# A change to a kernel

A Trainium2 kernel in raw Bass. Each change is traced through the code before it is run; then its result is given, and at the end why.

## The inputs

From the reference program:

~~~python
D_MODEL = 2048
BATCH = 1
SEQ = 512
DEPTH = 2
DEC_BATCH = 8
DEC_SEQ = 4
PAST_LEN = 1024
PAGE_SIZE = 128
N_A_LAYERS = DEPTH // 2
N_B_LAYERS = DEPTH - N_A_LAYERS
D_RNN = (D_MODEL * 5) // 4
LRU_BLOCK = 256
N_LRU_BLOCKS = D_RNN // LRU_BLOCK
CONV_W = 4
LRU_C = 8.0
HEAD_DIM = 128
N_HEADS = D_MODEL // HEAD_DIM
KV_HEADS = 4
GROUP = N_HEADS // KV_HEADS
ATT_WIDTH = N_HEADS * HEAD_DIM
KV_WIDTH = KV_HEADS * HEAD_DIM
Q_BLOCK = 128
LOGIT_BIAS_INIT = -8.0
EPS = 1e-6
kernel_name = "yoco_rglru_stickbreaking_step"
~~~

The reference program's inputs, by name, type and shape:

~~~text
x_prompt: float32 [1, 512, 2048]
x_sample: float32 [8, 4, 2048]
cache_k: float32 [80, 128, 4, 128]
cache_v: float32 [80, 128, 4, 128]
state_conv: float32 [8, 1, 3, 2560]
state_h: float32 [8, 1, 2560]
page_table: int32 [8, 8]
g_pre: float32 [2, 2048]
g_post: float32 [2, 2048]
a_w_in: float32 [1, 2048, 5120]
a_conv_w: float32 [1, 4, 2560]
a_conv_b: float32 [1, 2560]
a_w_r: float32 [1, 10, 256, 256]
a_b_r: float32 [1, 2560]
a_w_i: float32 [1, 10, 256, 256]
a_b_i: float32 [1, 2560]
a_lambda: float32 [1, 2560]
a_w_out: float32 [1, 2560, 2048]
kv_norm: float32 [2048]
w_k: float32 [2048, 512]
w_v: float32 [2048, 512]
b_w_in: float32 [1, 2048, 4096]
b_logit: float32 [1, 16]
b_w_out: float32 [1, 2048, 2048]
~~~

## The kernel

This version passes the check below. Parts that the changes do not touch are left out, as marked.

~~~python
from contextlib import ExitStack
import concourse.bass as bass
from concourse import mybir
F32 = mybir.dt.float32
F32R = mybir.dt.float32r
BF16 = mybir.dt.bfloat16
I32 = mybir.dt.int32
ALU = mybir.AluOpType
ACT = mybir.ActivationFunctionType
P = 128
D = 2048
KD = D // P
# ... lines 13 to 16 left out
HALF = TOK // 2
RNN = 2560
KR = RNN // P
# ... lines 20 to 25 left out
NH, NKV, GRP = 16, 4, 4
# ... lines 27 to 36 left out
G_PRE0, G_PRE1, G_POST0, G_POST1, G_KV = range(5)
# ... lines 38 to 44 left out
B_FULL, B_SPLIT = KD - 6, 6
# ... lines 46 to 51 left out
E_FULL, E_SPLIT = KD - 6, 6
EH0 = E0 + 2 * E_FULL
H_UNITS = 4 * E_SPLIT
UNITS = EH0 + H_UNITS
# ... lines 56 to 58 left out
SQ3 = B_FULL + 2 * B_SPLIT
SE0 = SD0 + 2 * NKV + 2 * NH
SH0 = SE0 + E_FULL
RESIDUAL_AT = [2 * E_SPLIT + 2 + o * 9 // KD for o in range(KD)]
# ... lines 63 to 80 left out
        self.eng, self.sem, self.origin, self.local = eng, sem, 0, 0
    def done(self, ins):
        ins.then_inc(self.sem, 1)
        self.local += 1
        self.eng.wait_ge(self.sem, self.origin + self.local)
# ... lines 86 to 91 left out
def build(nc, a, out):
    ctx = ExitStack()
    with ctx:
        def sem(name):
            return ctx.enter_context(nc.semaphore(name))
# ... lines 97 to 107 left out
        Y, Y_AT = sb("Y", [P, KR, TOK])
        raw, _ = sb("raw", [P, 2, UT, P])
        WS, _ = sb("WS", [P, 2, 2, UT, P], F32R)
        GW, GW_AT = sb("GW", [P, 2, 2, BLK])
        GWS, GWS_AT = sb("GWS", [P, 2, 2, 2, BLK], F32R)
        T, T_AT = sb("T", [P, 12, 572])
        RS, _ = sb("RS", [P, TOK])
        CH, CH_AT = sb("CH", [P, KR, CROWS])
        C8, _ = sb("C8", [P, 2, KR])
        SM, _ = sb("SM", [P, 8, KR])
        GN, _ = sb("GN", [P, KD, 5])
        SO, SO_AT = sb("SO", [P, KR, SCOLS])
        IDN, _ = sb("IDN", [P, P])
        ONE, _ = sb("ONE", [P, P])
        TRI, _ = sb("TRI", [P, 2, P], F32R)
        HIDE, _ = sb("HIDE", [P, 2 * P], BF16)
        IDR, _ = sb("IDR", [P, P], BF16)
        BIAS, _ = sb("BIAS", [P, NH])
        QS, _ = sb("QS", [P, NH * NS + GRP * NT])
        KST, _ = sb("KST", [P, NKV, NS])
        VST, _ = sb("VST", [P, KVW])
        PT, _ = sb("PT", [1, NB * NPAGE], I32)
        KVP = [sb("KVP0", [P, 4, SEQ], F32R, offset=GWS_AT)[0], sb("KVP1", [P, 4, SEQ], F32R, offset=Y_AT + KD * TOK * 4)[0]]
        KPG = [sb("KPG0", [P, 4, KVW], offset=GWS_AT)[0], sb("KPG1", [P, 4, KVW], offset=U_AT + 2 * KD * TOK * 4)[0]]
        VPG, _ = sb("VPG", [P, 4, KVW], offset=U_AT + 2 * KD * TOK * 4 + 4 * KVW * 4)
        KPT, _ = sb("KPT", [P, 4, KVW], offset=Y_AT + KD * TOK * 4)
        WPT, _ = sb("WPT", [P, 2, SEQ], offset=GW_AT)
        RUN, _ = sb("RUN", [P, SEQ], offset=CH_AT)
        NEW, _ = sb("NEW", [P, KR * SCOLS], offset=SO_AT)
        YO, _ = sb("YO", [P, 3, D], offset=U_AT)
# ... lines 138 to 141 left out
        WSX, _ = sb("WSX", [P, 2, 2, UT, P], F32R, offset=U_AT + 32 * TOK * 4)
        NRM, _ = sb("NRM", [P, 3, TOK], offset=U_AT + 32 * TOK * 4)
        SSQ, _ = sb("SSQ", [P, 4, 5])
        RT, _ = sb("RT", [P, 5, 5])
# ... lines 146 to 149 left out
        PS = ctx.enter_context(nc.psum_tensor("PS", [P, 2, 2, 512], F32))
# ... lines 151 to 156 left out
        x_back = [sem(f"x_back{n}") for n in range(4)]
# ... lines 158 to 177 left out
        q_high = sem("q_high")
        q_low = sem("q_low")
        sgb_ready = sem("sgb_ready")
        silu_done = sem("silu_done")
        qk_done = sem("qk_done")
        z_abs = sem("z_abs")
        z_out = sem("z_out")
        l_ready = sem("l_ready")
        sp_ready = sem("sp_ready")
        logs_ready = sem("logs_ready")
        sp_high = sem("sp_high")
        sp_low = sem("sp_low")
        later_done = sem("later_done")
        arg_ready = sem("arg_ready")
        rest_done = sem("rest_done")
        at_exp = sem("at_exp")
        at_high = sem("at_high")
        at_low = sem("at_low")
        pv_done = sem("pv_done")
        o_out = sem("o_out")
# ... lines 198 to 203 stand in the diff
        half_in = [sem("half_in0"), sem("half_in1")]
        keys_in = [sem("keys_in0"), sem("keys_in1")]
        values_in = sem("values_in")
        last_values_in = sem("last_values_in")
        kp_t = sem("kp_t")
        kp_even = sem("kp_even")
        kp_odd = sem("kp_odd")
        kp_used = sem("kp_used")
        d_mask = sem("d_mask")
        d_cleared = sem("d_cleared")
        d_rows = sem("d_rows")
        d_rows_t = sem("d_rows_t")
        d_consts = sem("d_consts")
        d_z = sem("d_z")
        d_zout = sem("d_zout")
        d_l = sem("d_l")
        d_scan = sem("d_scan")
        d_arg = sem("d_arg")
        d_exp = sem("d_exp")
        d_at = sem("d_at")
# ... lines 224 to 241 left out
        unit_done = sem("unit_done")
        strip_out = sem("strip_out")
# ... lines 244 to 252 left out
        x_sq = sem("x_sq")
# ... lines 254 to 302 left out
        HALF_COLS = (0, P, HALF - P)
        def half(h):
            return slice(h * HALF, (h + 1) * HALF)
        def split_strip(v):
            hs = v // 2
            return hs, E_FULL + hs % E_SPLIT, hs // E_SPLIT
        def b_strip(v):
            hs = v // 3
            return hs, B_FULL + hs % B_SPLIT, hs // B_SPLIT
# ... lines 312 to 335 left out
        def _(sp):
# ... lines 337 to 343 left out
            def load_unit(m, slot, src, tiles=UT, reused=True):
                if reused:
                    sp.wait_ge(w_low, m - 1)
                sp.dma_start(raw[:, slot, 0:tiles, :], src).then_inc(unit_in[slot], 16)
# ... lines 348 to 371 left out
            sp.dma_start(BIAS[:], a["b_logit"].to_broadcast([P, NH])).then_inc(bias_in, 16)
# ... lines 373 to 388 left out
            def reload(h, o):
# ... lines 390 to 392 left out
                sp.dma_start(T[:, o % 4, half(h)], xT[o][:, half(h)]).then_inc((x_back, x_back2)[h][o % 4], 16)
# ... lines 394 to 429 left out
            for o in range(KD):
                sp.wait_ge(x1_sum[0], o + 1)
                sp.wait_ge(x1_sum[1], o + 1)
                sp.dma_start(x1T[o], Y[:, o, :]).then_inc(x1_kept, 16)
# ... lines 434 to 481 left out
            with sp.Fori(1, E_FULL // 2) as i:
                load_pair_e(i)
            def reload_half(h, o):
                n = KD * h + o
                sp.wait_ge(x1_kept, 16 * KD)
                if n >= 4:
                    sp.wait_ge(y_sum, n - 3)
                else:
                    sp.wait_ge(d_out, 1)
                sp.dma_start(T[:, o % 4, half(h)], x1T[o][:, half(h)]).then_inc(x_back[o % 4], 16)
            for v in range(H_UNITS):
                hs, o, h = split_strip(v)
                u = v % 2
                if v >= 4:
                    sp.wait_ge(w_low, EH0 + v - 3)
                elif v < 2:
                    sp.wait_ge(w_low, EH0 + v - 1)
# ... lines 499 to 501 left out
                if v == 2 * E_SPLIT:
# ... lines 503 to 521 left out
        def _(pool):
# ... lines 523 to 543 left out
            def fold(of, m, slot, gain):
                pool.wait_ge(unit_in[slot], of * 8 + 16 * (m // 2 + 1 - RING2))
                g = GN[:, slot * UT:(slot + 1) * UT, gain:gain + 1].to_broadcast([P, UT, P])
                pool.tensor_tensor(raw[:, slot], raw[:, slot], g, ALU.mult).then_inc(w_fold, 1)
            def fold_first(n):
# ... lines 549 to 553 left out
                g = GN[:, n % 2 * UT:(n % 2 + 1) * UT, G_KV:G_KV + 1].to_broadcast([P, UT, P])
                pool.tensor_tensor(half_raw(v), half_raw(v), g, ALU.mult).then_inc(w_fold, 1)
            def add_square(n, par, norm_no, first):
                pool.wait_ge(x_sq, n + 1)
# ... lines 558 to 562 left out
                else:
                    pool.wait_ge(sq_sum, n)
                    ins = pool.tensor_tensor(T[:, 6, 0:TOK], T[:, 6, 0:TOK], sq, ALU.add)
# ... lines 566 to 580 left out
            def add_half_square(hs):
                cols = half(hs // B_SPLIT)
                pool.wait_ge(x_sq, B_FULL + hs + 1)
                pool.wait_ge(sq_sum, B_FULL + hs)
                pool.tensor_tensor(T[:, 6, cols], T[:, 6, cols], T[:, 4 + hs % 2, cols], ALU.add).then_inc(sq_sum, 1)
            for hs in range(2 * B_SPLIT - 2):
                if hs != B_SPLIT - 1:
                    add_half_square(hs)
# ... lines 589 to 618 left out
            for n in range(2):
                add_square(SQ3 + n, n, 3, n == 0)
            with pool.Fori(1, E_FULL // 2) as i:
                for n in range(2):
                    add_square(i * 2 + (SQ3 + n), n, 3, False)
# ... lines 624 to 627 left out
            for hs in range(2 * E_SPLIT):
                if hs % E_SPLIT == E_SPLIT - 1:
                    continue
                n = SQ3 + E_FULL + hs
                cols = half(hs // E_SPLIT)
                pool.wait_ge(x_sq, n + 1)
                pool.wait_ge(sq_sum, n)
                pool.tensor_tensor(T[:, 6, cols], T[:, 6, cols], T[:, 4 + hs % 2, cols], ALU.add).then_inc(sq_sum, 1)
# ... lines 636 to 638 left out
        def _(pe):
# ... lines 640 to 643 left out
            def unit(m, slot, s, tiles, hi_of, lo_of, first, last, wait_tile=None, at_tile=None):
                pe.wait_ge(w_low, m + 1)
                for c, kt in enumerate(tiles):
# ... lines 647 to 650 left out
                    for h in range(2):
                        cols = slice(h * HALF, (h + 1) * HALF)
                        ins = three_pass(PS[:, s % 2, h, 0:HALF], WS[:, slot, 0, c, :], WS[:, slot, 1, c, :],
                                         U[:, hi_of(kt), cols], U[:, lo_of(kt), cols],
                                         first and c == 0, last and c == len(tiles) - 1)
                ins.then_inc(unit_done, 1)
# ... lines 657 to 664 left out
            for t in range(KD):
                ins = pe.transpose(PS[:, 1, 0, t * 5:(t + 1) * 5], grow[:, t * P:(t + 1) * P], IDN[0:5, 0:5])
# ... lines 667 to 684 left out
            def first_tile(kt, strips=(0, 1)):
# ... lines 686 to 692 left out
                for s in strips:
                    for h in range(2):
                        cols = slice(h * HALF, (h + 1) * HALF)
                        ins = three_pass(PS[:, s, h, 0:HALF], w[:, s, 0, kt % UT, :], w[:, s, 1, kt % UT, :],
                                         U[:, kt, cols], U[:, KD + kt, cols], kt == 0, kt == KD - 1)
                    if kt % UT == UT - 1:
                        ins.then_inc(unit_done, 1)
# ... lines 700 to 712 left out
            def norm_sums(k, acc):
                for h in range(2):
                    ins = pe.matmul(Z[:, 0, h, 0:HALF], ONE[:], acc[:, h * HALF:(h + 1) * HALF], start=True, stop=True)
                ins.then_inc(ms_done, 1)
            def block_a(i, first):
                for s in range(2 if first else 0, 4):
                    pe.wait_ge(strip_out, i * 4 + (s - 1))
# ... lines 720 to 725 left out
                for o in range(2):
                    for g in range(2):
# ... lines 728 to 730 left out
                        for k in range(2):
                            for h in range(2):
                                cols = slice(h * HALF, (h + 1) * HALF)
                                ins = three_pass(Z[:, g, h, 0:HALF], GWS[:, 0, g, k, o * P:(o + 1) * P],
# ... lines 735 to 740 left out
            def pair_b(i, at_end=None):
                for s in range(2):
                    pe.wait_ge(strip_out, i * 2 + (SB0 + s - 1))
# ... lines 744 to 752 left out
            for n, (s, u) in enumerate(B_FIRST):
                if u == 0:
                    pe.wait_ge(strip_out, SB0 + s - 1)
# ... lines 756 to 768 left out
            def half_unit_b(v):
                hs, o, h = b_strip(v)
                u = v % 3
                pe.wait_ge(w_low, BH0 + v + 1)
                if u == 0:
                    pe.wait_ge(strip_out, SBH0 + hs - 1)
                parts = half_parts(v)
                for c in range(B_TILES[u]):
                    kt = u * UT + c
                    ins = three_pass(PS[:, o % 2, h, 0:HALF], parts[:, 0, c, :], parts[:, 1, c, :],
                                     U[:, y_slot(kt, 0), half(h)], U[:, y_slot(kt, 1), half(h)], kt == 0, kt == KR - 1)
                ins.then_inc(unit_done, 1)
            def token_sums(z, h, last, squares):
                for n, row in enumerate((6, 4 + last)):
                    if n:
                        pe.wait_ge(x_sq, squares)
                    for t, c in enumerate(HALF_COLS):
                        ins = pe.matmul(z[:, t:t + 1], T[:, row, h * HALF + c:h * HALF + c + P], ONE[:, 0:1],
# ... lines 787 to 795 left out
            def first_spread(h):
                pe.wait_ge(diag_ready, 2 + h)
                pe.matmul(Z[:, 1, 1, 0:HALF], ONE[:], T[:, 7, half(h)], start=True, stop=True).then_inc(ms_done, 1)
            def square_sum(h, o):
                pe.wait_ge(x1_sq[h], o + 1)
                pe.matmul(Z[:, 0, h, 0:HALF], ONE[:], T[:, 4 + o % 2, half(h)], start=o == 0, stop=o == KD - 1,
# ... lines 802 to 810 left out
            def first_head(h, kt, s):
# ... lines 812 to 814 left out
                return three_pass(PS[:, s, h, 0:HALF], parts[:, 0, c, :], parts[:, 1, c, :], U[:, x_hi(kt), half(h)],
                                  U[:, x_lo(kt), half(h)], kt == 0, kt == KD - 1)
# ... lines 817 to 832 left out
            for kt in range(KD):
                for s in range(2):
                    if kt == 0:
                        pe.wait_ge(strip_out, SD0 - 1 + s)
                    ins = first_head(1, kt, s)
                    if kt % UT == UT - 1:
                        ins.then_inc(unit_done, 1)
# ... lines 840 to 887 left out
            def turn_kv(k, which):
                if k == 0:
                    pe.wait_ge(kv_scaled, which + 1)
                else:
                    pe.wait_ge(strip_out, SD0 + HEAD_STRIPS * k + which + 1)
# ... lines 893 to 989 left out
            def new_scores():
                pe.wait_ge(strip_out, SD0 + HEAD_STRIPS * NKV)
# ... lines 992 to 1024 left out
            for n in range(4, D_UNITS):
# ... lines 1026 to 1029 left out
                if n % 2 == 0:
                    pe.wait_ge(strip_out, SD0 + n // 2 - 1)
# ... lines 1032 to 1042 left out
            def first_half(u, h, at_tile=None):
                pe.wait_ge(w_low, E0 + u + 1)
                if u == 0:
                    if h == 0:
                        pe.wait_ge(strip_out, SE0 - 1)
                    else:
                        pe.wait_ge(y2_new, 1)
                cols = slice(h * HALF, (h + 1) * HALF)
                for c in range(UT):
# ... lines 1052 to 1055 left out
                    ins = three_pass(PS[:, 0, h, 0:HALF], WS[:, u, 0, c, :], WS[:, u, 1, c, :], U[:, x_hi(kt), cols],
                                     U[:, x_lo(kt), cols], kt == 0, kt == KD - 1)
                if h == 1:
                    ins.then_inc(unit_done, 1)
            weights_turn(NHALF - 1)
            sums_turn(0)
            first_half(0, 0, lambda c: values(NHALF - 1) if c == 5 else None)
            first_half(1, 0, lambda c: sums_turn(1) if c == 4 else None)
            for u in range(2):
                first_half(u, 1)
            def pair_e(i, first):
                for s in range(2 if first else 0, 4):
                    if s % 2 == 0:
                        pe.wait_ge(strip_out, i * 2 + (SE0 + s // 2 - 1))
                    unit(i * 4 + (E0 + s), s % 2, s // 2, range(s % 2 * UT, (s % 2 + 1) * UT), x_hi, x_lo,
                         s % 2 == 0, s % 2 == 1)
            pair_e(0, True)
            with pe.Fori(1, E_FULL // 2) as i:
                pair_e(i, False)
            def half_unit(v):
                hs, o, h = split_strip(v)
                u = v % 2
# ... lines 1078 to 1083 stand in the diff
                    ins = three_pass(PS[:, o % 2, h, 0:HALF], parts[:, 0, c, :], parts[:, 1, c, :],
                                     U[:, x_hi(kt), half(h)], U[:, x_lo(kt), half(h)], kt == 0, kt == KD - 1)
                ins.then_inc(unit_done, 1)
            def half_sums(h):
                pe.wait_ge(sq_sum, SQ3 + E_FULL + E_SPLIT * (h + 1) - 1)
                token_sums(Z[:, 0, 0], h, (2 * E_SPLIT - 1) % 2, SQ3 + E_FULL + E_SPLIT * (h + 1))
            def half_spread(h):
                pe.wait_ge(diag_ready, 4 + h)
                pe.matmul(Z[:, 0, 1, 0:HALF], ONE[:], T[:, 7, 0:HALF], start=True, stop=True).then_inc(ms_done, 1)
            def turn_out(h, o):
                n = KD * h + o
                pe.wait_ge(y_sum, n + 1)
                if n >= 2:
                    pe.wait_ge(yt_out, n - 1)
                for t in range(2):
                    c = (2 * h + t) * P
                    ins = pe.transpose(Z[:, 1, o % 2, t * P:(t + 1) * P], Y[:, o, c:c + P], IDN[:])
                if h == 1:
                    ins = pe.transpose(Z[0:NS, 0, o % 2, 0:P], Y[:, o, SEQ:TOK], IDN[:])
                ins.then_inc(yt_done, 1)
            for v in range(H_UNITS):
                half_unit(v)
                if v == 2 * E_SPLIT:
                    half_sums(0)
                if v == 2 * E_SPLIT + 1:
# ... lines 1109 to 1120 left out
        def _(act):
            def high(m, slot, n, tiles=UT, done=None, folded=False):
                act.wait_ge(unit_done, m - 1 if done is None else done)
# ... lines 1124 to 1127 left out
                nc.scalar.activation(WS[:, slot, 0, 0:tiles, :], raw[:, slot, 0:tiles, :], ACT.Copy).then_inc(w_high, 1)
# ... lines 1129 to 1135 left out
            def square_x(c, t):
# ... lines 1137 to 1140 left out
                nc.scalar.activation(T[0:rows, 4 + n % 2, 0:4 * P], xin[0:rows, t, c * 4 * P:(c + 1) * 4 * P], ACT.Square,
                                     accum_out=SSQ[0:rows, c, t:t + 1]).then_inc(ssq_done, 1)
            def x_split(f):
                act.wait_ge(x_out, f + 1)
                nc.scalar.activation(U[:, f, :], T[:, f % 4, 0:TOK], ACT.Copy,
                                     scale=GN[:, f, G_PRE0:G_PRE0 + 1]).then_inc(x_high, 1)
            def first_split(m):
                if m < 4:
                    act.wait_ge(unit_in[m % 2], 16 * (m // 2 + 1))
                    nc.scalar.activation((WS, WSX)[m // 2][:, m % 2, 0], raw[:, m % 2], ACT.Copy).then_inc(w_high, 1)
# ... lines 1151 to 1175 left out
            nc.scalar.activation(SM[:, 1, :], SM[:, 0, :], ACT.Exp, scale=-1.0).then_inc(lam_abs, 1)
            def chain_decay(i):
# ... lines 1178 to 1180 left out
                for j in range(2):
                    nc.scalar.activation(T[:, 8 + j, 0:TOK], T[:, 4 + j, 0:TOK], ACT.Tanh,
                                         scale=C8[:, 1, bass.ds(i * 2 + j, 1)]).then_inc(decay, 1)
                for j in range(2):
                    nc.scalar.activation(T[:, 4 + j, 0:TOK], T[:, 4 + j, 0:TOK], ACT.Exp,
                                         scale=C8[:, 0, bass.ds(i * 2 + j, 1)]).then_inc(decay, 1)
# ... lines 1187 to 1190 left out
            def sigmoid_gate(i, j):
                act.wait_ge(strip_out, i * 4 + (3 + j))
                nc.scalar.activation(T[:, j, SW:SW + TOK], Y[:, bass.ds(i * 2 + j, 1), :].rearrange("p o n -> p (o n)"),
                                     ACT.Sigmoid).then_inc(sg_ready, 1)
            def y_split(kt):
                act.wait_ge(y_done, kt + 1)
                if kt >= 2:
                    act.wait_ge(unit_done, A_UNITS - 1 if kt < 2 + UT else A_UNITS)
                if kt >= 2 + KD:
                    act.wait_ge(gates_done, 4 * NBLK)
                nc.scalar.activation(U[:, y_slot(kt, 0), :], Y[:, kt, :], ACT.Copy).then_inc(y_high, 1)
            def block_a(i, first, last=False):
                for s in range(8):
# ... lines 1204 to 1209 left out
                    if s == 1:
# ... lines 1211 to 1213 left out
                        nc.scalar.activation(GWS[:, 0], GW[:], ACT.Copy).then_inc(gw_high, 1)
                    if s == 2 and not first:
                        chain_root(i - 1)
                    if s in (3, 5):
                        j = (s - 3) // 2
                        act.wait_ge(xc_ready, i * 2 + (j + 1))
                        nc.scalar.activation(U[:, 32 + 2 * j, :], T[:, 2 + j, 0:TOK], ACT.Copy).then_inc(xc_high, 1)
# ... lines 1221 to 1231 left out
                for o in range(2):
                    for g in range(2):
                        act.wait_ge(gates_done, i * 4 + (2 * o + g + 1))
                        nc.scalar.activation(
                            T[:, 4 + 2 * g + o, 0:TOK].rearrange("p (a n) -> p a n", a=2), Z[:, g, :, 0:HALF],
# ... lines 1237 to 1247 left out
            def square(n, par, src):
                if not isinstance(n, int) or n >= 2:
                    act.wait_ge(sq_sum, n - 1)
                nc.scalar.activation(T[:, 4 + par, 0:TOK], src, ACT.Square).then_inc(x_sq, 1)
            def pair_b(i, first):
                for n in range(6):
# ... lines 1254 to 1261 left out
                    if n == (5 if first else 4):
                        act.wait_ge(strip_out, i * 2 + (SB0 + 1))
                        square(i * 2, 0, y_one(Y[:, bass.ds(i * 2, 1), :]))
                act.wait_ge(strip_out, i * 2 + (SB0 + 2))
                square(i * 2 + 1, 1, y_one(Y[:, bass.ds(i * 2 + 1, 1), :]))
# ... lines 1267 to 1269 left out
            def half_high_b(v):
                if v < 2:
                    act.wait_ge(unit_done, BH0 + v - 1)
                elif v >= 4:
                    act.wait_ge(unit_done, BH0 + v - 3)
# ... lines 1275 to 1280 left out
                nc.scalar.activation(half_parts(v)[:, 0, 0:b_tiles(v)], half_raw(v)[:, 0:b_tiles(v)], ACT.Copy).then_inc(w_high, 1)
            def half_square_b(hs):
                o, h = b_strip(3 * hs)[1:]
                act.wait_ge(strip_out, SBH0 + hs + 1)
                act.wait_ge(sq_sum, B_FULL + hs - 1)
                nc.scalar.activation(T[:, 4 + hs % 2, half(h)], Y[:, o, half(h)], ACT.Square).then_inc(x_sq, 1)
# ... lines 1287 to 1289 left out
            def x1_split(h, o):
                act.wait_ge(x1_sum[h], o + 1)
                nc.scalar.activation(U[:, o, half(h)], Y[:, o, half(h)], ACT.Copy).then_inc(x1_high[h], 1)
# ... lines 1293 to 1296 left out
                nc.scalar.activation(T[:, 4 + o % 2, half(h)], Y[:, o, half(h)], ACT.Square).then_inc(x1_sq[h], 1)
# ... lines 1298 to 1312 left out
            for o in range(KD):
                x1_split(1, o)
                if o in (UT - 2, UT):
# ... lines 1316 to 1318 left out
                    nc.scalar.activation(T[:, 6 + which, half(0)], PS[:, which, 0, 0:HALF], ACT.Copy)
                if o == UT + 1:
                    high(D0 + 4, 0, 0, done=D0 + 1, folded=True)
            for which in range(2):
                act.wait_ge(unit_done, D0 + 3 + which)
                act.wait_ge(ms_done, 4 + which)
                nc.scalar.activation(T[:, 6 + which, half(1)], PS[:, which, 1, 0:HALF], ACT.Copy).then_inc(strip_out, 1)
            high(D0 + 5, 1, 0, done=D0 + 3, folded=True)
            root2()
            def exp_logits(k, g, s):
# ... lines 1329 to 1334 left out
                nc.scalar.activation(T[:, 1, q], Z[:, 0, s % 2, q], ACT.Abs, scale=SCALE, bias=bias).then_inc(z_abs, 1)
                nc.scalar.activation(T[:, 0, q], Z[:, 0, s % 2, q], ACT.Identity, scale=SCALE, bias=bias).then_inc(z_out, 1)
                act.wait_ge(z_abs, n + 1)
                steps.done(nc.scalar.activation(T[:, 1, q], T[:, 1, q], ACT.Exp, scale=-1.0))
# ... lines 1339 to 1346 left out
            def at_split(k, g, s):
# ... lines 1348 to 1352 left out
                nc.scalar.activation(U[:, 38, q], T[:, 4, q], ACT.Copy).then_inc(at_high, 1)
            def sp_split(k, g, s):
# ... lines 1355 to 1361 left out
                nc.scalar.activation(U[:, 36, q], T[:, 2, q], ACT.Copy).then_inc(sp_high, 1)
            def turned(k, which):
# ... lines 1364 to 1366 left out
                nc.scalar.activation(T[:, 9 + which, 0:SEQ], Z[:, 0, 0, :], ACT.Copy)
                small = VST[0:NS, k * DH:(k + 1) * DH] if which else T[0:NS, 11, 0:DH]
                nc.scalar.activation(small, Z[0:NS, 0, 1, 0:P], ACT.Copy).then_inc(kv_t_out, 1)
            def v_split(k):
# ... lines 1371 to 1373 left out
                nc.scalar.activation(KVP[k % 2][:, 2, :], T[:, 10, 0:SEQ], ACT.Copy).then_inc(v_high, 1)
            def k_split(k):
# ... lines 1376 to 1379 left out
                else:
                    act.wait_ge(strip_out, SD0 + HEAD_STRIPS * k + 1)
                if k >= 2:
                    act.wait_ge(qk_done, 16 * (k - 1))
                nc.scalar.activation(KVP[k % 2][:, 0, :], T[:, 6, 0:SEQ], ACT.Copy).then_inc(k_high, 1)
            def q_split(i, k, g):
                act.wait_ge(strip_out, SD0 + i + 1)
                if k or g >= 2:
                    act.wait_ge(qk_done, k * 16 + 4 * (g - 1))
                nc.scalar.activation(U[:, 32 + 2 * (g % 2), 0:SEQ], T[:, 5, 0:SEQ], ACT.Copy).then_inc(q_high, 1)
            def gate_sigmoid(i, k, g):
                n = GATES.index((k, g))
                act.wait_ge(strip_out, SD0 + i + 1)
                if n:
                    act.wait_ge(silu_done, n)
                src = T[:, 6, 0:TOK] if g else Y[:, k * GRP, :]
                nc.scalar.activation(T[:, 8, 0:TOK], src, ACT.Sigmoid).then_inc(sgb_ready, 1)
# ... lines 1397 to 1409 left out
            def key_copy(c):
# ... lines 1411 to 1415 left out
                nc.scalar.activation(KPT[:, c % 4, :], KT, ACT.Copy).then_inc(kp_even, 1)
            def one_plus_exp(src, tile):
                steps.done(nc.scalar.activation(tile, src, ACT.Abs))
                steps.done(nc.scalar.activation(tile, tile, ACT.Exp, scale=-1.0))
# ... lines 1420 to 1434 left out
            def weight_copy(e, rows=P):
# ... lines 1436 to 1440 left out
                nc.scalar.activation(WPT[0:rows, e % 2, :], WT[0:rows], ACT.Copy).then_inc(d_wt_out, 1)
            def sums_copy(h):
                act.wait_ge(d_pv, 9 * h + 9)
                nc.scalar.activation(OE[h], OS, ACT.Copy).then_inc(d_sums, 1)
            def y2_split(o):
                act.wait_ge(unit_done, E0 - 1 if o < UT else E0)
                act.wait_ge(silu_done, GATES.index((o // GRP, o % GRP)) + 1)
                nc.scalar.activation(U[:, o, 0:SEQ], Y[:, o, 0:SEQ], ACT.Copy).then_inc(y2_high, 1)
# ... lines 1449 to 1508 left out
                weight_copy(event(j))
            gate_sigmoid(D_UNITS // 2 - 1, NKV - 1, GRP - 1)
            high(E0 + 1, 1, (E0 + 1) // 2 - RING2)
            for o in range(UT, KD):
                y2_split(o)
                if o == 10:
                    sums_copy(1)
            act.wait_ge(d_out, 1)
            nc.scalar.activation(U[:, 0:KD, SEQ:TOK], Y[:, 0:KD, SEQ:TOK], ACT.Copy).then_inc(y2_new_high, 1)
            def pair_e(i, first, last):
                for s in range(4):
                    if not (first and s == 0) and not (last and s == 3):
                        high(i * 4 + (E0 + s + 1), (s + 1) % 2, i * 2 + ((E0 + s + 1) // 2 - RING2))
                    if s == 3:
                        act.wait_ge(strip_out, i * 2 + (SE0 + 1))
                        square(i * 2 + SQ3, 0, y_one(Y[:, bass.ds(i * 2, 1), :]))
                act.wait_ge(strip_out, i * 2 + (SE0 + 2))
                square(i * 2 + (SQ3 + 1), 1, y_one(Y[:, bass.ds(i * 2 + 1, 1), :]))
            pair_e(0, True, False)
            with act.Fori(1, E_FULL // 2) as i:
# ... lines 1529 to 1537 stand in the diff
            def stage(h, o):
                act.wait_ge(yt_done, KD * h + o + 1)
                cols = slice(o * P, (o + 1) * P)
                if h == 1:
                    nc.scalar.activation(YO[0:NS, 2, cols], Z[0:NS, 0, o % 2, 0:P], ACT.Copy)
                nc.scalar.activation((YO0, YO)[h][:, 0:2, cols], Z[:, 1, o % 2, 0:2 * P].rearrange("p (t n) -> p t n", t=2),
                                     ACT.Copy).then_inc(yt_out, 1)
            def half_high(v):
                if v >= 4:
                    act.wait_ge(unit_done, EH0 + v - 3)
                elif v < 2:
                    act.wait_ge(unit_done, EH0 + v - 1)
                if v // 2 % 2:
                    act.wait_ge(half_in[v % 2], 16 * (v // 4 + 1))
                else:
                    act.wait_ge(unit_in[v % 2], 16 * (EH0 // 2 - RING2 + v // 4 + 1))
                nc.scalar.activation(half_parts(v)[:, 0], half_raw(v), ACT.Copy).then_inc(w_high, 1)
            half_high(1)
            for v in range(H_UNITS):
                if v + 2 < H_UNITS:
                    half_high(v + 2)
                if v and v % 2 == 0:
# ... lines 1560 to 1565 stand in the diff
            half_square(2 * E_SPLIT - 1)
            for o in range(KD):
                if RESIDUAL_AT[o] + 3 >= H_UNITS:
                    stage(0, o)
            half_root(1)
            for o in range(KD):
                stage(1, o)
        @block.vector
        def _(dve):
            steps = Steps(dve, dve_step)
            V = nc.vector
            def low(m, slot, tiles=UT):
                dve.wait_ge(w_high, m + 1)
                V.tensor_tensor(WS[:, slot, 1, 0:tiles, :], raw[:, slot, 0:tiles, :],
                                WS[:, slot, 0, 0:tiles, :].bitcast(F32), ALU.subtract).then_inc(w_low, 1)
            V.memset(SSQ[:], 0.0).then_inc(ssq_clear, 1)
            dve.wait_ge(rows_t, 1)
            V.tensor_copy(GN[:], PS[:, 1, 0, 0:5 * KD].rearrange("p (t c) -> p t c", c=5)).then_inc(rows_c, 1)
            def first_rest(m):
                dve.wait_ge(w_high, m + 1)
                ws = (WS, WSX)[m // 2 % 2] if m < 4 else WS
# ... lines 1587 to 1600 left out
            def x_rest(f):
                dve.wait_ge(x_high, f + 1)
                V.scalar_tensor_tensor(U[:, KD + f, :], T[:, f % 4, 0:TOK], GN[:, f, G_PRE0:G_PRE0 + 1],
                                       U[:, f, :].bitcast(F32), ALU.mult, ALU.subtract).then_inc(x_low, 1)
            ms, y, r, t = (RT[:, n, :] for n in range(4))
            for f in range(KD):
# ... lines 1607 to 1611 left out
                if f == KD - 2:
                    dve.wait_ge(ssq_done, 20)
                    steps.done(V.tensor_tensor(SSQ[:, 0:2, :], SSQ[:, 0:2, :], SSQ[:, 2:4, :], ALU.add))
                    steps.done(V.tensor_tensor(ms, SSQ[:, 0, :], SSQ[:, 1, :], ALU.add))
                    V.tensor_scalar(ms, ms, 1.0 / D, EPS, ALU.mult, ALU.add).then_inc(ms_out, 1)
# ... lines 1617 to 1620 left out
            steps.done(V.tensor_scalar(t, t, -0.5, 1.5, ALU.mult, ALU.add))
# ... lines 1622 to 1627 left out
            steps.done(V.tensor_copy(RS[:], z_flat(0)))
# ... lines 1629 to 1631 left out
            def norm2():
# ... lines 1633 to 1635 left out
                V.tensor_scalar(halves(ms), Z[:, 0, :, 0:HALF], 1.0 / D, EPS, ALU.mult, ALU.add).then_inc(ms_out, 1)
                low(D0 + 5, 1)
                dve.wait_ge(ms_root, 4)
                steps.done(V.reciprocal(RS[:], y))
                steps.done(V.tensor_tensor(t, RS[:], RS[:], ALU.mult))
                steps.done(V.tensor_tensor(t, t, ms, ALU.mult))
                steps.done(V.tensor_scalar(t, t, -0.5, 1.5, ALU.mult, ALU.add))
                steps.done(V.tensor_tensor(RS[:], RS[:], t, ALU.mult))
            def y_tile(i, j):
                return Y[:, bass.ds(i * 2 + j, 1), :].rearrange("p o n -> p (o n)")
            def param(i, j, row):
                return CH[:, bass.ds(i * 2 + j, 1), row]
            def branch(i, j):
                xp, xc = T[:, j, :], T[:, 2 + j, 0:TOK]
                ps = PS[:, j % 2]
                dve.wait_ge(unit_done, 3 + j if isinstance(i, int) and i == 0 else i * 8 + 2 * (j + 1))
                V.tensor_tensor(xp[:, SW:SW + HALF], ps[:, 0, 0:HALF], RS[:, 0:HALF], ALU.mult)
                V.tensor_tensor(xp[:, SW + HALF:XPS], ps[:, 1, 0:SEQ - HALF], RS[:, HALF:SEQ], ALU.mult)
# ... lines 1654 to 1656 left out
                ins = V.tensor_tensor(smp[:, :, SW:SW + NT],
                                      ps[:, 1, SEQ - HALF:HALF].rearrange("p (b t) -> p b t", t=NT),
                                      RS[:, SEQ:TOK].rearrange("p (b t) -> p b t", t=NT), ALU.mult)
                ins.then_inc(strip_out, 1)
                dve.wait_ge(strip_out, i * 4 + (j + 1))
                xcs = xc[:, SEQ:TOK].rearrange("p (b t) -> p b t", t=NT)
                V.tensor_scalar(xc[:, 0:SEQ], xp[:, 0:SEQ], param(i, j, 0), param(i, j, ROW_CB), ALU.mult, ALU.add)
                steps.done(V.tensor_scalar(xcs, smp[:, :, 0:NT], param(i, j, 0), param(i, j, ROW_CB), ALU.mult, ALU.add))
                for k in range(1, CW):
                    V.scalar_tensor_tensor(xc[:, 0:SEQ], xp[:, k:k + SEQ], param(i, j, k), xc[:, 0:SEQ], ALU.mult, ALU.add)
                    ins = V.scalar_tensor_tensor(xcs, smp[:, :, k:k + NT], param(i, j, k), xcs, ALU.mult, ALU.add)
# ... lines 1668 to 1674 left out
            def out_gate(i, j):
                dve.wait_ge(unit_done, i * 8 + (4 + 2 * (j + 1)))
                V.tensor_tensor(halves(y_tile(i, j)), PS[:, j % 2, :, 0:HALF], halves(RS[:]), ALU.mult).then_inc(strip_out, 1)
# ... lines 1678 to 1684 left out
            def one_minus_a2(i):
                dve.wait_ge(decay, i * 4 + 4)
                for j in range(2):
# ... lines 1688 to 1690 left out
                    V.scalar_tensor_tensor(q, q, 1.0, T[:, 8 + j, 0:TOK], ALU.add, ALU.mult).then_inc(q_ready, 1)
            def recur(i, j):
# ... lines 1693 to 1700 left out
                steps.done(V.tensor_tensor(b0, b0, SM[:, 5, 0:NB], ALU.add))
                steps.done(V.tensor_tensor_scan(h, av, b, 0.0, ALU.mult, ALU.add))
# ... lines 1703 to 1706 left out
            def decay_rates():
                dve.wait_ge(lam_abs, 1)
                e, s_, s2, q = (SM[:, n, :] for n in (1, 2, 3, 4))
                steps.done(V.tensor_scalar(s_, e, 2.0, None, ALU.add))
# ... lines 1711 to 1714 left out
                for n in (17, 15, 13, 11, 9, 7, 5, 3):
                    steps.done(V.scalar_tensor_tensor(q, q, 1.0 / n, s2, ALU.add, ALU.mult))
                steps.done(V.scalar_tensor_tensor(q, q, 1.0, s_, ALU.add, ALU.mult))
                steps.done(V.tensor_scalar(s2, CH[:, :, ROW_LAM], -1.0, 0.0, ALU.mult, ALU.max))
                steps.done(V.scalar_tensor_tensor(s_, q, 2.0, s2, ALU.mult, ALU.add))
                steps.done(V.tensor_scalar(C8[:, 0, :], s_, -LRU_C, None, ALU.mult))
                steps.done(V.tensor_scalar(C8[:, 1, :], s_, LRU_C, None, ALU.mult))
            def y_rest(kt):
                dve.wait_ge(y_high, kt + 1)
                V.tensor_tensor(U[:, y_slot(kt, 1), :], Y[:, kt, :], U[:, y_slot(kt, 0), :].bitcast(F32),
# ... lines 1725 to 1780 left out
            def out_tile(of, m, n, par):
                dve.wait_ge(unit_done, m)
                V.tensor_copy(halves(y_one(Y[:, bass.ds(of + n, 1), :])), PS[:, par, :, 0:HALF]).then_inc(strip_out, 1)
# ... lines 1784 to 1809 left out
            def half_out_b(hs):
                o, h = b_strip(3 * hs)[1:]
                dve.wait_ge(unit_done, BH0 + 3 * hs + 3)
                V.tensor_copy(Y[:, o, half(h)], PS[:, o % 2, h, 0:HALF]).then_inc(strip_out, 1)
            def first_norm(h):
                hms, hy, hr, ht = (RT[:, n, 0:3] for n in range(4))
                dve.wait_ge(ms_done, 2 + 2 * h)
                V.tensor_scalar(hms, Z[:, 1, 0, 0:3], 1.0 / D, EPS, ALU.mult, ALU.add).then_inc(ms_out, 1)
# ... lines 1818 to 1821 left out
                steps.done(V.tensor_scalar(ht, ht, -0.5, 1.5, ALU.mult, ALU.add))
                steps.done(V.tensor_tensor(hr, hr, ht, ALU.mult))
                diag = T[:, 7, half(h)]
                for n in range(2):
                    V.tensor_scalar(diag[:, n * P:(n + 1) * P], IDN[:], hr[:, n:n + 1], None, ALU.mult)
                V.tensor_scalar(diag[:, 2 * P:HALF], IDN[:, P - HALF % P:P], hr[:, 2:3], None, ALU.mult).then_inc(diag_ready, 1)
            def first_scale(h):
                dve.wait_ge(ms_done, 3 + 2 * h)
                steps.done(V.tensor_copy(RS[:, half(h)], Z[:, 1, 1, 0:HALF]))
            def x1_tile(h, o):
                y = Y[:, o, half(h)]
                steps.done(V.scalar_tensor_tensor(y, y, GN[:, o, G_POST0:G_POST0 + 1], RS[:, half(h)], ALU.mult, ALU.mult))
                dve.wait_ge((x_back, x_back2)[h][o % 4], 16 * (o // 4 + 1))
                V.tensor_tensor(y, y, T[:, o % 4, half(h)], ALU.add).then_inc(x1_sum[h], 1)
            def x1_rest(h, o):
                dve.wait_ge(x1_high[h], o + 1)
                V.tensor_tensor(U[:, KD + o, half(h)], Y[:, o, half(h)], U[:, o, half(h)].bitcast(F32), ALU.subtract).then_inc(x1_low[h], 1)
# ... lines 1839 to 1868 left out
            for which in range(2):
                dve.wait_ge(strip_out, SD0 + 1 + which)
                V.tensor_tensor(T[:, 6 + which, 0:TOK], T[:, 6 + which, 0:TOK], RS[:], ALU.mult).then_inc(kv_scaled, 1)
# ... lines 1872 to 1874 left out
            def softplus(k, g, s):
# ... lines 1876 to 1879 left out
                V.scalar_tensor_tensor(T[:, 2, q], T[:, 0, q], 0.0, T[:, 1, q], ALU.max, ALU.add).then_inc(sp_ready, 1)
# ... lines 1881 to 1896 left out
            def head_out(k, g):
                dve.wait_ge(pv_done, k * 16 + 4 * g + 4)
                y = Y[:, k * GRP + g, 0:SEQ]
# ... lines 1900 to 1903 left out
            def strip(i):
                kind, k, g = STRIPS[i]
                ps = PS[:, i % 2]
                dve.wait_ge(unit_done, D0 + 2 * i + 2)
                if kind == "q":
                    V.tensor_tensor(T[:, 5, 0:HALF], ps[:, 0, 0:HALF], RS[:, 0:HALF], ALU.mult)
                    V.tensor_tensor(T[:, 5, HALF:SEQ], ps[:, 1, 0:SEQ - HALF], RS[:, HALF:SEQ], ALU.mult)
                    qs = QS[:, k * P:(k + 1) * P].rearrange("p (b g t) -> p b g t", b=NB, g=GRP)[:, :, g, :]
                    V.tensor_tensor(qs, ps[:, 1, SEQ - HALF:HALF].rearrange("p (b t) -> p b t", t=NT),
                                    RS[:, SEQ:TOK].rearrange("p (b t) -> p b t", t=NT), ALU.mult).then_inc(strip_out, 1)
                    return
                if kind == "gate":
# ... lines 1916 to 1918 left out
                    to = T[:, 6, 0:TOK] if g else Y[:, k * GRP, :]
# ... lines 1920 to 1923 left out
                V.tensor_tensor(halves(to), ps[:, :, 0:HALF], halves(RS[:]), ALU.mult).then_inc(strip_out, 1)
                if kind == "k":
                    dve.wait_ge(strip_out, SD0 + i + 1)
                    steps.done(V.tensor_copy(KST[:, k, :], T[:, 6, SEQ:TOK]))
            def silu(k, g):
                n = GATES.index((k, g))
                dve.wait_ge(sgb_ready, n + 1)
                y = Y[:, k * GRP + g, :]
# ... lines 1932 to 1966 left out
            def new_rows():
                dve.wait_ge(d_mask, 1)
                for n in range(2):
                    ins = V.tensor_copy(ROWS[0:1].rearrange("p (k n g t) -> p n k g t", k=NKV, n=2, g=GRP)[:, n],
                                        BIAS[0:1, :].rearrange("p (k g) -> p k g", g=GRP).unsqueeze(3).to_broadcast([1, NKV, GRP, NT]))
                ins.then_inc(d_rows, 1)
            def new_logits():
# ... lines 1974 to 1977 left out
                V.tensor_scalar(new_z, SC[:, 0:NS], SCALE, LBIAS, ALU.mult, ALU.add).then_inc(d_zout, 1)
            def new_tokens():
                earlier = LATER.unsqueeze(1).to_broadcast([P, NB, NT])
# ... lines 1981 to 1983 left out
                steps.done(V.scalar_tensor_tensor(new_sp, new_z, 0.0, new_l, ALU.max, ALU.add))
# ... lines 1985 to 1987 left out
                for t in range(NT - 2, -1, -1):
                    steps.done(V.tensor_tensor(later_[:, :, t], later_[:, :, t + 1], sp_[:, :, t + 1], ALU.add))
                V.tensor_tensor(new_sum, later_[:, :, 0], sp_[:, :, 0], ALU.add)
                V.tensor_tensor(new_arg, new_rest, new_later, ALU.subtract).then_inc(d_arg, 1)
            def new_weights():
                earlier = LATER.unsqueeze(1).to_broadcast([P, NB, NT])
# ... lines 1994 to 1996 left out
            def logits(j):
# ... lines 1998 to 2000 left out
                V.tensor_scalar(DZ[j % 2], SC, SCALE, LBIAS, ALU.mult, ALU.add).then_inc(d_zout, 1)
            def run_sums(j):
# ... lines 2003 to 2006 left out
                steps.done(V.scalar_tensor_tensor(DL[j % 2], DZ[j % 2], 0.0, DL[j % 2], ALU.max, ALU.add))
                last = by_sequence(DL[j % 2], 4)[:, :, PAGE - 1]
                carry = new_sum[:, j // 2:j // 2 + 4] if j % 8 == 0 else by_sequence(DI[(j - 1) % 2], 4)[:, :, 0]
                steps.done(V.tensor_tensor(last, last, carry, ALU.add))
                V.tensor_tensor_scan(DI[j % 2][:, ::-1], RUN[:, ::-1], DL[j % 2][:, ::-1], 0.0, ALU.mult, ALU.add).then_inc(d_scan, 1)
                dve.wait_ge(d_scan, j + 1)
                V.tensor_tensor(DZ[j % 2], DZ[j % 2], DI[j % 2], ALU.subtract).then_inc(d_arg, 1)
            def y2_rest(o):
                dve.wait_ge(y2_high, o + 1)
                V.tensor_tensor(U[:, KD + o, 0:SEQ], Y[:, o, 0:SEQ], U[:, o, 0:SEQ].bitcast(F32), ALU.subtract).then_inc(y2_low, 1)
# ... lines 2017 to 2071 left out
            for h in range(2):
                dve.wait_ge(silu_done, NH)
                dve.wait_ge(d_turned, h + 1)
                for k in range(NKV):
                    n0 = SEQ + 4 * h * NT
                    y = Y[:, k * GRP:(k + 1) * GRP, n0:n0 + 4 * NT].rearrange("p g (b t) -> p g b t", t=NT)
                    o = (KT, SC)[h].rearrange("p (b k r) -> p k b r", b=4, k=NKV)[:, k, :, 0:GRP * NT]
                    ins = V.tensor_tensor(y, y, o.rearrange("p b (g t) -> p g b t", t=NT), ALU.mult)
            ins.then_inc(d_out, 1)
            dve.wait_ge(d_out, 1)
            dve.wait_ge(y2_new_high, 1)
            V.tensor_tensor(U[:, KD:2 * KD, SEQ:TOK], Y[:, 0:KD, SEQ:TOK], U[:, 0:KD, SEQ:TOK].bitcast(F32),
                            ALU.subtract).then_inc(y2_new, 1)
            def pair_e(i, first, last):
                for s in range(4):
                    if not (first and s == 0) and not (last and s == 3):
                        low(i * 4 + (E0 + s + 1), (s + 1) % 2)
                    if s == 2:
                        out_tile(i * 2, i * 4 + (E0 + 2), 0, 0)
                out_tile(i * 2, i * 4 + (E0 + 4), 1, 1)
            pair_e(0, True, False)
            with dve.Fori(1, E_FULL // 2) as i:
                pair_e(i, False, False)
# ... lines 2095 to 2101 stand in the diff
                V.tensor_scalar(hms, Z[:, 0, 0, 0:3], 1.0 / D, EPS, ALU.mult, ALU.add).then_inc(ms_out, 1)
                dve.wait_ge(ms_root, 5 + h)
                steps.done(V.reciprocal(hr, hy))
                steps.done(V.tensor_tensor(ht, hr, hr, ALU.mult))
                steps.done(V.tensor_tensor(ht, ht, hms, ALU.mult))
                steps.done(V.tensor_scalar(ht, ht, -0.5, 1.5, ALU.mult, ALU.add))
                steps.done(V.tensor_tensor(hr, hr, ht, ALU.mult))
                for n in range(2):
                    V.tensor_scalar(T[:, 7, n * P:(n + 1) * P], IDN[:], hr[:, n:n + 1], None, ALU.mult)
                V.tensor_scalar(T[:, 7, 2 * P:HALF], IDN[:, P - HALF % P:P], hr[:, 2:3], None, ALU.mult).then_inc(diag_ready, 1)
            def half_scale(h):
                dve.wait_ge(ms_done, 7 + 2 * h)
                steps.done(V.tensor_copy(RS[:, half(h)], Z[:, 0, 1, 0:HALF]))
            def half_residual(h, o):
                y = Y[:, o, half(h)]
                steps.done(V.scalar_tensor_tensor(y, y, GN[:, o, G_POST1:G_POST1 + 1], RS[:, half(h)], ALU.mult, ALU.mult))
                dve.wait_ge(x_back[o % 4], 16 * (5 + 4 * h + o // 4))
                V.tensor_tensor(y, y, T[:, o % 4, half(h)], ALU.add).then_inc(y_sum, 1)
            def half_low(v):
                dve.wait_ge(w_high, EH0 + v + 1)
                parts = half_parts(v)
                V.tensor_tensor(parts[:, 1], half_raw(v), parts[:, 0].bitcast(F32), ALU.subtract).then_inc(w_low, 1)
            half_low(1)
            for v in range(H_UNITS):
                if v + 2 < H_UNITS:
                    half_low(v + 2)
                if v and v % 2 == 0:
                    half_out(v // 2 - 1)
                if v == 2 * E_SPLIT + 1:
                    half_norm(0)
                if v == 2 * E_SPLIT + 2:
                    half_scale(0)
                for o in range(KD):
                    if RESIDUAL_AT[o] == v:
                        half_residual(0, o)
# ... lines 2137 to 2144 stand in the diff
_OUTS = [(1, SEQ, D), (NB, NT, D), (1, 1, SW, RNN), (1, 1, RNN), (1, SEQ, NKV, DH), (1, SEQ, NKV, DH),
         (NB, 1, SW, RNN), (NB, 1, RNN), (NB, NT, NKV, DH), (NB, NT, NKV, DH)]
def kernel(**inputs):
    import numpy as _np
    import concourse.bacc as _bacc
    from concourse import mybir as _mybir
    from concourse.bass_utils import run_bass_kernel_spmd as _run
    nc = _bacc.Bacc("TRN2", target_bir_lowering=False, num_devices=1)
    arrays, ins = {}, {}
    for name in _INS:
        x = _np.ascontiguousarray(inputs[name])
        arrays[f"in_{name}_dram"] = x
        ins[name] = nc.dram_tensor(f"in_{name}_dram", x.shape, _mybir.dt.from_np(x.dtype), kind="ExternalInput").ap()
    outs = [nc.dram_tensor(f"out_{i}_dram", shape, _mybir.dt.float32, kind="ExternalOutput").ap()
            for i, shape in enumerate(_OUTS)]
    build(nc, ins, outs)
    r = _run(nc, [arrays], core_ids=[0])
    return tuple(r.results[0][f"out_{i}_dram"] for i in range(len(_OUTS)))
~~~

## The check

Each version is built for the chip and then run in the instruction-level simulator with its race detector on. The run must end, and the outputs must be finite and agree with the reference within bounds. A version can fail by a data race, a semaphore race, a deadlock, NaN or inf, wrong values, a read of memory that it has not written, or a refusal by the build. The simulator fills memory that was never written with NaN and refuses most reads of bytes that still belong to an earlier tile.

## Change 1, to the kernel above

~~~diff
--- before.py
+++ after.py
@@ -198,6 +198,7 @@
         y2_high = sem("y2_high")
         y2_low = sem("y2_low")
         y_sum = sem("y_sum")
+        y_scaled = sem("y_scaled")
         yt_done = sem("yt_done")
         yt_out = sem("yt_out")
         first_stored = sem("first_stored")
@@ -1078,6 +1079,8 @@
                 pe.wait_ge(w_low, EH0 + v + 1)
                 if u == 0:
                     pe.wait_ge(strip_out, SH0 + hs - 1)
+                    if hs >= E_SPLIT + 2:
+                        pe.wait_ge(x_sq, SQ3 + E_FULL + hs - 1)
                 parts = half_parts(v)
                 for c in range(UT):
                     kt = u * UT + c
@@ -1529,9 +1532,17 @@
                 pair_e(i, False, False)
             def half_square(hs):
                 o, h = split_strip(2 * hs)[1:]
-                act.wait_ge(strip_out, SH0 + hs + 1)
                 act.wait_ge(sq_sum, SQ3 + E_FULL + hs - 1)
-                nc.scalar.activation(T[:, 4 + hs % 2, half(h)], Y[:, o, half(h)], ACT.Square).then_inc(x_sq, 1)
+                if h == 0:
+                    act.wait_ge(strip_out, SH0 + hs + 1)
+                    src = Y[:, o, half(0)]
+                else:
+                    act.wait_ge(unit_done, EH0 + 2 * hs + 2)
+                    src = PS[:, o % 2, 1, 0:HALF]
+                nc.scalar.activation(T[:, 4 + hs % 2, half(h)], src, ACT.Square).then_inc(x_sq, 1)
+            def scale_full(o):
+                nc.scalar.activation(Y[:, o, half(1)], Y[:, o, half(1)], ACT.Copy,
+                                     scale=GN[:, o, G_POST1:G_POST1 + 1]).then_inc(y_scaled, 1)
             def half_root(h):
                 act.wait_ge(ms_out, 5 + h)
                 nc.scalar.activation(RT[:, 1, 0:3], RT[:, 0, 0:3], ACT.Sqrt).then_inc(ms_root, 1)
@@ -1560,6 +1571,10 @@
                     half_square(v // 2 - 1)
                 if v == 2 * E_SPLIT + 1:
                     half_root(0)
+                if 2 * E_SPLIT <= v < 2 * E_SPLIT + E_FULL:
+                    if v == 2 * E_SPLIT:
+                        act.wait_ge(strip_out, SH0)
+                    scale_full(v - 2 * E_SPLIT)
                 for o in range(KD):
                     if RESIDUAL_AT[o] + 3 == v:
                         stage(0, o)
@@ -2095,7 +2110,11 @@
             def half_out(hs):
                 o, h = split_strip(2 * hs)[1:]
                 dve.wait_ge(unit_done, EH0 + 2 * hs + 2)
-                V.tensor_copy(Y[:, o, half(h)], PS[:, o % 2, h, 0:HALF]).then_inc(strip_out, 1)
+                if h == 0:
+                    V.tensor_copy(Y[:, o, half(0)], PS[:, o % 2, 0, 0:HALF]).then_inc(strip_out, 1)
+                else:
+                    V.tensor_scalar(Y[:, o, half(1)], PS[:, o % 2, 1, 0:HALF], GN[:, o, G_POST1:G_POST1 + 1], None,
+                                    ALU.mult).then_inc(strip_out, 1)
             def half_norm(h):
                 hms, hy, hr, ht = (RT[:, n, 0:3] for n in range(4))
                 dve.wait_ge(ms_done, 6 + 2 * h)
@@ -2137,8 +2156,22 @@
             half_out(2 * E_SPLIT - 1)
             half_norm(1)
             half_scale(1)
-            for o in range(KD):
-                half_residual(1, o)
+            dve.wait_ge(y_scaled, E_FULL)
+            def last_scale(o, n):
+                y = Y[:, o:o + n, half(1)]
+                steps.done(V.tensor_tensor(y, y, RS[:, half(1)].unsqueeze(1).to_broadcast([P, n, HALF]), ALU.mult))
+            def last_residual(o):
+                for r in range(o, o + 2):
+                    dve.wait_ge(x_back[r % 4], 16 * (9 + r // 4))
+                y = Y[:, o:o + 2, half(1)]
+                V.tensor_tensor(y, y, T[:, o % 4:o % 4 + 2, half(1)], ALU.add).then_inc(y_sum, 2)
+            for o in (0, 2):
+                last_scale(o, 2)
+                last_residual(o)
+            for o in range(4, KD, 4):
+                last_scale(o, 4)
+                last_residual(o)
+                last_residual(o + 2)
 _INS = ["x_prompt", "x_sample", "cache_k", "cache_v", "state_conv", "state_h", "page_table", "g_pre", "g_post",
         "a_w_in", "a_conv_w", "a_conv_b", "a_w_r", "a_b_r", "a_w_i", "a_b_i", "a_lambda", "a_w_out", "kv_norm",
         "w_k", "w_v", "b_w_in", "b_logit", "b_w_out"]
~~~

### Trace

1. The hunks in order.
- Names: adds semaphore `y_scaled`.
- PE `half_unit`: for `hs >= E_SPLIT + 2`, a wait on `x_sq` before PS[o%2, h] is overwritten.
- ACT `half_square`: for h = 1, the source changes from Y to PS[:, o%2, 1] and the gate from `strip_out` to `unit_done`. New `scale_full` rewrites Y[:, o, half(1)] in place.
- ACT loop: `scale_full(0..9)` at v = 12..21.
- DVE `half_out`: for h = 1, applies GN column G_POST1 while evacuating.
- DVE tail: `half_residual(1, o)` gives way to `last_scale` (2 or 4 tiles) and `last_residual` (2 tiles, `y_sum` by 2).

2. Constants: KD = 16, HALF = 272, E_FULL = 10, E_SPLIT = 6, H_UNITS = 24, SQ3 = 10 + 12 = 22. Strips hs = 0..5 have h = 0 and hs = 6..11 have h = 1, with o = 10..15 in each. PS is [P,2,2,512] fp32, so each [parity, h] is one 2 KiB bank.

3. PE reuse of a bank that ACT now reads. Strip 8 (o = 12) overwrites PS[0,1], last filled by strip 6. Its wait is `x_sq >= 22+10+8-1 = 39`. The square of strip hs is number 32+hs and raises `x_sq` to 33+hs, so strip 6 gives 39. For strip 11 the wait is 42, which is strip 9's square. Strips 6 and 7 follow full tiles, whose PSUM was read only by `out_tile`, and `strip_out` covers that. The DVE reader remains covered by `strip_out >= SH0+hs-1`. Nothing shown writes PS after strip 11. Both readers are ordered with PE.

4. Is the PSUM data complete when ACT reads it? `half_unit` increments once per unit, and unit v = 2hs+1 brings `unit_done` to EH0+2hs+2. ACT waits for exactly that value, the same as `half_out`. The raw product is squared, before the gain, so the statistic is unchanged.

5. Two engines in one bank: for hs = 6..11, ACT's `src = PS[:, o % 2, 1, 0:HALF]` and DVE's `V.tensor_scalar(..., PS[:, o % 2, 1, 0:HALF], ...)` are released by the same `unit_done`, and nothing orders them. The Trainium skill's PSUM page says ScalarE-read against VectorE-read on one bank × quadrant raises `PSUM_COLLISION` on silicon, so on a chip this is a real hazard. Does it count as a data race in the check? The bytes are only read, and no result depends on their order. Whether the race detector treats two reads as a bank conflict is not settled by any printed line. This stays open as the main risk.

6. Does the new PE wait close a cycle? PE unit 2hs already needs `w_low` for that unit, hence ACT's `half_high(2hs)`, issued at ACT v = 2hs-2. `half_square(hs-2)` follows it directly at the same v. That square needs units through 2hs-3, already issued by PE, and `sq_sum >= 22+10+hs-3`. For PE strip 9, square 7 needs `sq_sum >= 38`. Pool skips hs = 5, so the sum stands at 37 until something advances it. The likely place is `half_sums(0)` at PE v = 12, whose increment is in left-out lines. That dependency existed before and precedes unit 18. Square 5 at ACT v = 12 feeds it without needing the new wait, which begins at unit 16. Stages before square 8 (ACT v = 18) are those with RESIDUAL_AT+3 = 17, so o = 0, 1. The PE turns for them are in left-out lines. Their position relative to unit 20 cannot be fixed exactly, but RESIDUAL_AT leaves several units of room.

7. T[:, 4+hs%2, half(1)] reuse: the `sq_sum` wait is unchanged and now comes first. Reordering two waits on one queue does not alter the condition. Pool and PE still wait on `x_sq`.

8. `scale_full`: at v = 12 it waits `strip_out >= SH0`, so all ten full tiles are in Y. Their earlier squares read the same bytes on ACT. By then `half_square(5)` has waited `sq_sum >= 36`, which needs those squares complete. DVE writes only half(0) in `half_residual(0, o)`, and `turn_out(0, o)` reads columns 0..255, so columns 272..543 are free. v = 12..21 gives o = 0..9, once each. Scale [P,1] fp32 from GN is the form `x_split` uses.

9. Split tiles: `half_out` for hs = 6..11 writes gain × product to Y[10..15, half(1)]. All sixteen tiles then hold exactly one gain factor. ACT no longer reads those columns, so dropping the `strip_out` wait leaves no stale read. DVE reads them later, after `half_norm(1)` has gone through `steps.done` waits on later DVE instructions. The Trainium skill gives DVE a strict FIFO queue but warns that a same-engine read-after-write needs a semaphore or an intervening op. Both are present here.

10. The tail waits `y_scaled >= 10`. ACT issues the tenth at v = 21, and `half_norm(1)` publishes `ms_out` before this wait, so `half_root(1)` is not blocked by it. `last_scale` covers (0,2), (2,2), (4,4), (8,4), (12,4): sixteen tiles once each. The operand `RS[:, half(1)].unsqueeze(1).to_broadcast([P, n, HALF])` has the shape of Y[:, o:o+n, half(1)]. `steps.done` orders the scale before the addition.

11. `last_residual` calls: 0, 2, 4, 6, ..., 14. With o even, `T[:, o % 4:o % 4 + 2]` is 0:2 or 2:4, matching tiles o and o+1. The waits `16 * (9 + r // 4)` equal the old `16 * (5 + 4 + r // 4)`. First trip: loads r = 0, 1 need `y_sum >= 13, 14`, and it stands at 16. At o = 6: r = 7 needs 20, and it stands at 22. At o = 14: r = 15 needs 28, and it stands at 30. No cycle from the load gates. The left-out SP lines could place another wait between two reloads, but none is visible.

12. Does the step of 2 release anything early? After tiles o and o+1 the value is 18+o. `turn_out(1, o+1)` wants 18+o, and `reload_half(1, o+4)` wants 17+o, with its slot already read. Nothing is early. Is the increment legal on a compute instruction? The Trainium skill's constraint list says "compute semaphores by 1". It records no build refusal of another value, so this is a small residual risk for H.

13. Numerics: (y·gain)·RS + x1 against (y·gain·RS) + x1 is the same order of products in fp32. No difference of note.

14. Weighing: bytes, counts and cycles close. Two points remain. ACT and DVE reading one bank together (step 5) comes first, at strip 6, and would be B if read pairs are counted. The increment of 2 (step 12) is minor. The riskiest new access against a writer is ACT's PSUM read, closed by `pe.wait_ge(x_sq, SQ3 + E_FULL + hs - 1)`. The forecast is a pass, with B as the alternative.

Verdict before the run: it passes the check (chance of passing: 62 in 100).

### Result

The version failed with a data race.

~~~text
PsumBankConflict: PSUM bank conflict (core 0): Activation READ(PS) and the earlier DVE READ(PS) both use PSUM bank 1, partitions 0-31, and nothing orders them: the earlier instruction is DVE instruction #1724 and engine Activation is only synchronized with DVE instructions through #1714.
Prior Instruction I-19251 : DVE TensorScalarPtr wait:S[unit_done]>=260 out=[dt.float32@Y_50_set+5712:[[10880, 128], [1, 272]]] in=[dt.float32@PS_set+512:[[2048, 128], [1, 272]], dt.float32@GN_60_set+53:[[80, 128], [1, 1]]] op0=AluOpType.mult reverse0=False op1=AluOpType.bypass reverse1=False apply_transpose=False is_tensor_scalar_addr=False is_scalar_tensor_tensor=False is_tensor_tensor_scan=False negate_second_output=False  update:S[strip_out]++1
Current Instruction I-16198 : ACT Activation wait:S[unit_done]>=260 out=[dt.float32@T_55_set+2560:[[6864, 128], [1, 272]]] in=[dt.float32@PS_set+512:[[2048, 128], [1, 272]], 0, 1, 0] func=ActivationFunctionType.Square  update:S[x_sq]++1
~~~

## Trying a fix

Step 5 found it. `unit_done>=260` releases both readers of bank 1 for strip 6: DVE #1724, and `Activation`, synchronized only through #1714. A repair must order the `h == 1` reads of strips 6 to 11; waiting on `half_out`'s `strip_out` does so and keeps the PSUM source.

~~~diff
--- before.py
+++ after.py
@@ -1538,5 +1538,5 @@
                     src = Y[:, o, half(0)]
                 else:
-                    act.wait_ge(unit_done, EH0 + 2 * hs + 2)
+                    act.wait_ge(strip_out, SH0 + hs + 1)
                     src = PS[:, o % 2, 1, 0:HALF]
                 nc.scalar.activation(T[:, 4 + hs % 2, half(h)], src, ACT.Square).then_inc(x_sq, 1)
~~~

`strip_out >= SH0 + hs + 1` comes after `half_out(hs)` has read the bank, and through it after both units of the strip. The `x_sq` wait still holds PE off the bank. At the same v, DVE issues `half_out` after `half_low`, as before the change, so no cycle appears. Risks left are faults the first message hid: the `y_sum` increment of 2 and the widened tail. Their counts close on the printed lines. Chance of passing: 86 in 100.

The patched version passed the check.

The pass confirms that ordering ACT's PSUM read after `half_out` clears the fault, and that the widened tail and `y_sum` step of 2 hid no second fault in this check; the patched version was not run on a chip. The patch cures the fault. It gives up the square's start straight from `unit_done`, but keeps the PSUM source. With ACT now reading last, PE's `x_sq` wait still guards the bank against overwriting.

## Why change 1 failed

The rule that decides is in the message and in the PSUM page that step 5 cites: two engines must not access one bank × quadrant together, reads included. That page measures such read pairs as raising the collision error and mostly returning wrong data, so a chip running them overlapped would be harmed (not run).

Before the change, `half_square` read Y after DVE's evacuation, so for strips 6 to 11 only DVE read these banks.

The trace in hindsight. Step 5 found the exact pair and the first strip, then went wrong in weighing it. It said "The bytes are only read, and no result depends on their order" and that the detector's treatment "is not settled by any printed line". The PSUM page cited in the same step says that read pairs collide and that colliding readers mostly get wrong data, so the first claim is false for a chip, and the run reports the pair as a bank conflict. Identical `unit_done` gates with no wait between the engines were printed, and that decided B.

Step 3 is right that both readers are ordered with PE, but that orders neither reader with the other. Step 14 repeats the error by making B depend on whether read pairs are counted.

Step 12's doubt over `then_inc(y_sum, 2)` drew no build refusal. The patched version keeps that increment and passes, which says nothing about a chip. The counts in steps 6, 8 and 11 hold on recount.

To carry over. When a change moves an engine's source from an SBUF copy back to PSUM, check that it is ordered against every other engine using that bank and quadrant, readers too. Two waits for the same producer count give no order between the two readers.
